# A change to a kernel

A Trainium2 kernel in raw Bass. Each change is traced through the code before it is run; then its result is given, and at the end why.

## The inputs

From the reference program:

~~~python
D_MODEL = 1024
BATCH = 1
SEQ = 512
DEPTH = 1
MEM_LEN = 256
POOL_WINDOWS = (2, 4, 8, 16)
POOL_GROUPS = 4
POOL_GROUP_DIM = D_MODEL // 8
POOL_DIM = POOL_GROUPS * POOL_GROUP_DIM
MLA_HEADS = 8
QK_NOPE_DIM = 128
QK_ROPE_DIM = 64
V_HEAD_DIM = 128
Q_LORA_RANK = 384
KV_LORA_RANK = 256
MLA_V_DIM = MLA_HEADS * V_HEAD_DIM
ROPE_THETA = 10000.0
Q_BLOCK = 128
XATTN_HEADS = 4
XATTN_HEAD_DIM = 128
XATTN_DIM = XATTN_HEADS * XATTN_HEAD_DIM
N_BRANCHES = 3
IN_SPLIT_SIZES = (POOL_DIM, Q_LORA_RANK, KV_LORA_RANK, QK_ROPE_DIM, XATTN_DIM, N_BRANCHES * D_MODEL)
D_IN = sum(IN_SPLIT_SIZES)
N_GROUPS = 4
EXPERTS_PER_GROUP = 8
N_EXPERTS = N_GROUPS * EXPERTS_PER_GROUP
TOP_K = 2
D_EXPERT = D_MODEL // 4
MOE_BLOCK = 128
RMS_EPS = 1e-6
NEG_INF = -1e30
DEPTH_2 = 2
HEAD_DIM = 64
A_Q_HEADS = 8
A_KV_HEADS = 2
WINDOW = 128
B_HEADS = 8
WIN_ROWS = 8
WIN_COLS = 16
QCOLS = 16
KCOLS = QCOLS + WIN_COLS
C_Q_HEADS = 8
C_KV_HEADS = 2
A_Q = A_Q_HEADS * HEAD_DIM
BRANCH_WIDTH = A_Q
def setup_inputs(seed=0):
    out = dict(first_inputs(seed))
    for name, value in second_inputs(seed + 1).items():
        if name != "x":
            out[name + "_2"] = value
    return out
def setup_inputs(seed=0):
    import zlib
    import numpy as np
    out = dict(_drawn_inputs(seed))
    spreads = {}
    factors = {'gate_b': 3.481,
     'q_norm_g': 3.494,
     'mem_norm_g': 3.924,
     'b_router_group': 5.914,
     'b_router_expert': 4.364,
     'ffn1_norm_2': 4.73,
     'mix_norm_2': 8.0,
     'sink_a_2': 8.0,
     'rpb_b_2': 6.037,
     'qnorm_c_2': 8.0,
     'knorm_c_2': 8.0,
     'ffn2_norm_2': 4.974,
     'final_norm_2': 2.728}
    for name, (base, spread) in spreads.items():
        noise = np.random.default_rng([zlib.crc32(name.encode()), seed]).standard_normal(out[name].shape)
        drawn = base * np.exp(spread * noise) if base else spread * noise
        out[name] = __import__('jax').numpy.asarray(drawn.astype(out[name].dtype))
    for name, factor in factors.items():
        out[name] = (out[name] * factor).astype(out[name].dtype)
    return out
~~~

## The kernel

This version passes the check below. Parts that the changes do not touch are left out, as marked.

~~~python
import math
from contextlib import ExitStack, contextmanager
import numpy as np
import concourse.bass as bass
from concourse import mybir
F32 = mybir.dt.float32
F32R = mybir.dt.float32r
I32 = mybir.dt.int32
ALU = mybir.AluOpType
ACT = mybir.ActivationFunctionType
AX = mybir.AxisListType
P = 128
D = 1024
DC = D // P
SEQ = 512
META = 16
L = SEQ + META
MEM = 256
HALF = L // 2
BANK = 512
N_ACC = 4
EPS = 1e-6
NEG = -1e30
GRID_W = 64
WIN_COLS = 16
PANEL = 8
# ... lines 27 to 30 left out
EXPERTS = 32
# ... lines 32 to 34 left out
MLA_PAIRS = 4
BRANCH_CHUNKS = 4
O4 = 8
# ... lines 38 to 44 stand in the diff
_at = 0
for _name, _n in (("ident", P), ("ones", P), ("pairs", P), ("rot64", P), ("rot32", P),
                  ("eps", 1), ("falling", PER_GROUP), ("invf", 1), ("causal", SEQ), ("rising", 16), ("rows_of", EXPERTS), ("steps", 25), ("count", P), ("ids", 16), ("w_row", 3), ("before", P), ("band", 400 + 272 + 144),
# ... lines 48 to 52 left out
G1 = {}
# ... lines 54 to 56 left out
    G1[_name] = _at
# ... lines 58 to 65 left out
class Tally:
# ... lines 67 to 70 left out
    def now(self, name):
        value = self.n.get(name, 0)
        for register, per in self.open:
            if per.get(name, 0):
                value = register * per[name] + value
        return value
    def next(self, name, k=1):
        self.n[name] = self.n.get(name, 0) + k
        return self.now(name)
    def half(self, name, plus):
# ... lines 81 to 84 left out
    def acc(self, b=None):
        if b is None:
            b, self.turn = self.turn, (self.turn + 1) % N_ACC
        return b, self.next(("acc", b))
    @contextmanager
    def loop(self, eng, times, first=0, **per):
        per = {(("acc", int(k[3:])) if k.startswith("acc") else k): v for k, v in per.items()}
        assert per["panel"] % 2 == 0, "a loop's body takes panels from both slots alike"
        before = dict(self.n)
        self.turn = first
        with eng.Fori(0, times) as i:
            self.open.append((i, per))
            yield i
            self.open.pop()
        did_all = {k: self.n.get(k, 0) - before.get(k, 0) for k in set(self.n) | set(before)}
        wrong = {k: did for k, did in did_all.items() if did not in (0, per.get(k, 0))}
        assert not wrong, f"the body of a loop counts {wrong}"
        for k, did in did_all.items():
            if did:
                self.n[k] = before.get(k, 0) + did * times
def flat(ap):
    return ap.rearrange("p a b -> p (a b)")
# ... lines 107 to 110 left out
MERGE4 = dict(panel=6, acc0=2, acc1=2, acc2=2, acc3=2, gate=4)
MERGE8 = dict(panel=8, acc0=2, acc1=2, acc2=2, acc3=2, gate=4)
# ... lines 113 to 127 left out
E_COLS = PANEL * P
W_COLS = 2 * E_COLS
PARTS = 3
class Step:
    def __init__(self, M, scores, lo, hi, turns, values, scale, mode="plain", table=None, head=None,
                 opens=False, closes=False, to=None, sink=None):
        self.M, self.scores, self.lo, self.hi, self.turns, self.values = M, scores, lo, hi, turns, values
# ... lines 135 to 153 left out
def build(nc, mem, x, meta, positions, tables, g1, g2, tab, w8, w11, wexp, y, rows_in, rows_out):
# ... lines 155 to 157 left out
    def sem(name):
        return ctx.enter_context(nc.semaphore(name))
    with ctx:
        X = sb("X", [P, DC, L])
        at = nc.sbuf_base
        h_hi = sb("h_hi", [P, DC, L], F32R)
        e_h_hi = nc.alloc_sbuf_tensor_at("e_h_hi", [P, 2 * W_COLS], F32, offset=at)
        at = nc.sbuf_base
        h_lo = sb("h_lo", [P, DC, L], F32R)
        e_h_lo = nc.alloc_sbuf_tensor_at("e_h_lo", [P, 2 * W_COLS], F32, offset=at)
        at = nc.sbuf_base
        hid_hi = sb("hid_hi", [P, HID, L], F32R)
# ... lines 170 to 176 stand in the diff
        w_hi = sb("w_hi", [P, 2, WIDE * P], F32R)
        e_w_hi = nc.alloc_sbuf_tensor_at("e_w_hi", [P, W_COLS], F32, offset=at)
        at = nc.sbuf_base
        w_lo = sb("w_lo", [P, 2, WIDE * P], F32R)
        e_w_lo = nc.alloc_sbuf_tensor_at("e_w_lo", [P, W_COLS], F32, offset=at)
        qb = sb("qb", [P, 4, L])
        kb = sb("kb", [P, 2, L])
        vb = sb("vb", [P, 2, 5, P])
        s_all = sb("s_all", [P, 4 * BANK])
        s_sb = s_all[:, 0:(AHEAD + 1) * 5 * P].rearrange("p (a c) -> p a c", c=5 * P)
        p_all = sb("p_all", [P, 2 * 2 * 3 * P])
        pT = p_all[:, 0:2 * 5 * P].rearrange("p (a b c) -> p a b c", a=2, b=5)
        t32 = sb("t32", [P, 3, L])
        cs = sb("cs", [P, 2, L])
        aux = sb("aux", [P, 2, 864])
        masks = sb("masks", [P, COLUMNS["band"][1]])
        const = sb("const", [P, RESIDENT])
        p1 = sb("p1", [P, N_G1])
# ... lines 195 to 200 left out
        ps = ctx.enter_context(nc.psum_tensor("ps", [P, 2 * N_ACC, BANK], F32))
        def table(name):
            return const[:, COLUMNS[name][0]:COLUMNS[name][0] + COLUMNS[name][1]]
        ident, ones, pairs = table("ident"), table("ones"), table("pairs")
        route_at = COLUMNS["rising"][0]
        n_route = COLUMNS["before"][0] + P - route_at
        def route_table(name):
# ... lines 208 to 217 stand in the diff
        raw_in = [sem(f"raw_in{i}") for i in range(2)]
        hi_done = sem("hi_done")
        lo_done = sem("lo_done")
        acc_full = [sem(f"acc_full{i}") for i in range(N_ACC)]
        acc_free = [sem(f"acc_free{i}") for i in range(N_ACC)]
        src_ready = sem("src_ready")
        squares = sem("squares")
        sums_ready = sem("sums_ready")
        normed_chunk = sem("normed_chunk")
        normed_hi = sem("normed_hi")
        h_ready = sem("h_ready")
        q_ready = sem("q_ready")
        raw_q = sem("raw_q")
# ... lines 231 to 241 left out
        gate_ready = sem("gate_ready")
        gate_used = sem("gate_used")
# ... lines 244 to 276 left out
        def acc(b, n):
            return ps[:, 2 * b:2 * b + 2, 0:HALF] if n == L else ps[:, 2 * b, 0:n]
# ... lines 279 to 379 left out
        def stretch(tile, at, n=E_COLS):
# ... lines 381 to 415 left out
        def _(pe):
# ... lines 417 to 423 left out
            def take(b=None):
                b, k = T.acc(b)
                pe.wait_ge(acc_free[b], k)
                return b
# ... lines 428 to 449 left out
            def h_all(n):
                return [h(k, n) for k in range(DC)]
            def norm_sum(n, src=None):
                pe.wait_ge(sums_ready, T.next("sums"))
                b = take()
                src = merged[:, 0, :] if src is None else src
                for bank, at, m in halves(n):
                    ins = pe.matmul(ps[:, 2 * b + bank, 0:m], ones, src[:, at:at + m], start=True, stop=True)
                ins.then_inc(acc_full[b], 1)
# ... lines 459 to 464 left out
            def linear(n, acts, ready=None):
                slot = panel()
                product(take(), n, [w(slot, k) for k in range(len(acts))], acts, ready)
# ... lines 468 to 579 left out
            def merge(n, o_at, deep, written=None):
                chunks = 2 * BRANCH_CHUNKS if deep else BRANCH_CHUNKS
                acts = [pair(hid_hi, hid_lo, o_at + k, n) for k in range(chunks)]
                written = written or (acc_free[ACC_O], T.now(("acc", ACC_O)) + 1)
                with T.loop(pe, 2, **(MERGE8 if deep else MERGE4)):
                    for two in range(2):
                        if deep:
                            for one in range(2):
                                linear(n, h_all(n))
                                pe.wait_ge(*written)
                                linear(n, acts)
                        else:
                            for one in range(2):
                                linear(n, h_all(n))
                            pe.wait_ge(*written)
                            slot = panel()
                            for one in range(2):
                                product(take(), n, [w(slot, 4 * one + k) for k in range(4)], acts)
            def out_proj(n):
                ready = (merged_ready, T.now("merged"))
                T.next("merged", DC)
                for d in range(DC):
                    ready = ready if d == 0 else None
                    linear(n, [pair(hid_hi, hid_lo, k, n) for k in range(DC)], ready)
            def normed():
# ... lines 605 to 621 stand in the diff
                attention(mem_steps())
            mem_written = (acc_free[ACC_O], T.now(("acc", ACC_O)) + 1)
# ... lines 624 to 633 left out
            pe.wait_ge(h_ready, T.now("h"))
# ... lines 635 to 835 left out
            def mixer():
                ready = normed()
                tiles = token_tiles(True)
                for kind in "abc":
# ... lines 840 to 856 left out
                    else:
# ... lines 858 to 864 left out
                        def query_sums(j):
# ... lines 866 to 874 left out
                            ins.then_inc(acc_full[b], 1)
# ... lines 876 to 884 left out
                        for j in range(4):
# ... lines 886 to 889 left out
                            small(rot_q if kind == "c" else rot, t32[:, (j + 1) % 3, :], L, ACC_O if j == 3 else None)
                        pe.wait_ge(q_ready, T.next("q"))
                        paired_attention(grouped_pairs(kind), GROUPED_A if kind == "a" else GROUPED_C,
# ... lines 893 to 899 stand in the diff
                mixer()
                ffn()
            norm_sum(L)
        @block.scalar
        def _(act):
            T = Tally()
            def split(m, count, width=PANEL):
                slot = m % 2
                act.wait_ge(raw_in[slot], 16 * count + 16)
                act.activation(w_hi[:, slot, 0:width * P], raw[:, slot, 0:width * P], ACT.Copy).then_inc(hi_done, 1)
            def full(b=None):
                b, k = T.acc(b)
                act.wait_ge(acc_full[b], k)
                return b, k
            def last_of_panel(b=None, then=PANEL):
                b, k = full(b)
                T.next("panel")
                split(T.n["panel"] + 1, T.half("panel", 1), then)
                return b, k
            def root(b, out, n, of):
                act.activation(out, acc(b, n), ACT.Sqrt, bias=table("eps"), scale=1.0 / of).then_inc(acc_free[b], 1)
            def norm(n, n_squares=0, src=None, of=D, to_h=False, to=None):
                if n_squares:
                    act.wait_ge(src_ready, T.next("src"))
                    for c in range(n_squares):
                        act.activation(merged[:, c, 0:n], src(c), ACT.Square).then_inc(squares, 1)
                b, k = full()
                root(b, as_acc(t32[:, 1, 0:n], n) if to is None else to, n, of)
                if to_h:
                    for c in range(DC):
                        act.wait_ge(normed_chunk, T.next("normed"))
                        act.activation(h_hi[:, c, 0:n], t32[:, 2 * (c % 2), 0:n], ACT.Copy).then_inc(normed_hi, 1)
# ... lines 932 to 960 left out
            def paired_attention(pairs, shape):
                base, turned = T.now("p_max"), T.now("p_turned")
                def exp(t, h):
# ... lines 964 to 972 left out
                    else:
                        act.activation(out, out, ACT.Exp, bias=top, scale=-1.0, accum_out=total).then_inc(p_exp, 1)
                def keep(t):
# ... lines 976 to 979 left out
                    src = turned_of(shape, 1)[:, 0:n * P].rearrange("p (m q) -> p m q", q=P)[:, :, 0:s.M]
                    act.activation(out, src, ACT.Copy).then_inc(p_copied[1], 1)
                def keep_inverse(t):
                    n = BANK if pairs[t].to != "meta" else pairs[t].M
                    full(ACC_O)
                    act.activation(spread[:, 0:n], ps[:, 2 * ACC_O + 1, 0:n], ACT.Copy).then_inc(p_spread, 1)
# ... lines 986 to 992 left out
                    if t and pairs[t - 1].closes:
                        keep_inverse(t - 1)
# ... lines 995 to 1030 stand in the diff
                T.acc()
                attention(mem_steps())
            act.wait_ge(src_ready, T.next("src"))
            for i in range(2):
                act.activation(cs[:, i, 0:SEQ], cs[:, i, 0:SEQ], ACT.Sin).then_inc(trig_ready, 1)
            several(3)
            T.acc()
            several(2)
# ... lines 1039 to 1045 stand in the diff
                last_of_panel()
                T.acc()
                for _ in range(2):
                    full()
                    last_of_panel()
                for _ in range(2):
# ... lines 1052 to 1063 stand in the diff
            norm(SEQ, to_h=True)
            full()
            T.next("panel")
# ... lines 1067 to 1070 left out
            for t in range(4):
                full(t)
                act.activation(h_rows[t], acc_flat(t), ACT.Copy).then_inc(acc_free[t], 1)
                act.drain().then_inc(h_rows_ready, 1)
            T.acc()
            T.acc()
            def keep_rows(s):
# ... lines 1078 to 1080 left out
                act.activation(y_rows[s % 2], acc_flat(2), ACT.Copy).then_inc(y_row, 1)
# ... lines 1082 to 1216 left out
        def _(ve):
            T = Tally()
            def full(b=None):
                b, k = T.acc(b)
                ve.wait_ge(acc_full[b], k)
                return b, k
            def skip(b=None):
                return T.acc(b)
            def settle():
                ve.drain()
            def rows(ap, n):
                return as_acc(ap, n)
            def two_parts(hi, lo, value, signal):
                ve.tensor_scalar(hi, value, 1.0, None, ALU.mult)
                settle()
                ve.tensor_tensor(lo, value, hi.bitcast(F32), ALU.subtract).then_inc(signal, 1)
            def norm_tail(n, src, gain, chunks, write):
                b, k = skip()
                ve.wait_ge(acc_free[b], k + 1)
                ve.reciprocal(t32[:, 1, 0:n], t32[:, 1, 0:n])
                settle()
                for c in range(chunks):
                    write(c, src(c), p_of(gain, c), t32[:, 1, 0:n])
            def p_of(gain, c):
                tile, at = gain
                return tile[:, at + c:at + c + 1]
            def to_parts(hi, lo, n):
                def write(c, v, g, r):
                    y = t32[:, 2 * (c % 2), 0:n]
                    ve.scalar_tensor_tensor(y, v, g, r, ALU.mult, ALU.mult)
                    settle()
                    two_parts(hi(c), lo(c), y, h_ready)
                return write
# ... lines 1250 to 1254 left out
                ve.tensor_tensor(total, total, tmp, ALU.add)
            def norm_of_summed(n, src, gain, write, layer=None):
                ve.drain().then_inc(sums_ready, 1)
                if layer is not None:
                    ve.wait_ge(layer_in, layer)
                norm_tail(n, src, gain, DC, write)
            def norm(n, src, gain, write, chunks=DC):
                ve.drain().then_inc(src_ready, 1)
                base = T.now("squares")
                T.next("squares", chunks)
                for c in range(1, chunks):
                    if c > 1:
                        settle()
                    ve.wait_ge(squares, base + (c + 1))
                    ins = ve.tensor_tensor(merged[:, 0, 0:n], merged[:, 0, 0:n], merged[:, c, 0:n], ALU.add)
                ins.then_inc(sums_ready, 1)
                norm_tail(n, src, gain, chunks, write)
            def sum_squares(total, tmp, parts):
                ve.tensor_tensor(total, parts[0], parts[0], ALU.mult)
                for part in parts[1:]:
                    ve.tensor_tensor(tmp, part, part, ALU.mult)
                    settle()
                    ve.tensor_tensor(total, total, tmp, ALU.add)
                    settle()
            def small_tail(b, k, r, src, gain, at, chunks):
# ... lines 1280 to 1282 left out
                write = to_parts(lambda c: hid_hi[:, at + c, 0:SEQ], lambda c: hid_lo[:, at + c, 0:SEQ], SEQ)
                for c in range(chunks):
                    write(c, src[:, c, 0:SEQ], p_of(gain, c), r)
# ... lines 1286 to 1291 stand in the diff
            def scaled_raw(out, use=None):
                scaled(out, use)
                ve.drain().then_inc(raw_q, 1)
# ... lines 1295 to 1299 left out
            def copy_raw(out, n):
                copy(out, n)
                ve.drain().then_inc(raw_q, 1)
# ... lines 1303 to 1311 left out
            def turned_part(tmp, n, b=None):
                b, k = full(b)
                ve.tensor_tensor(rows(tmp, n), acc(b, n), rows(cs[:, 1, 0:n], n), ALU.mult).then_inc(acc_free[b], 1)
# ... lines 1315 to 1320 left out
            def attention(steps, kind, base=0):
                def first(t):
# ... lines 1323 to 1351 left out
                def finish(s):
# ... lines 1353 to 1356 left out
                    src = o[:, 0:BANK].rearrange("p (c q) -> p c q", c=1)
# ... lines 1358 to 1368 left out
            def paired_attention(pairs, shape, where, begun=None, later=None):
# ... lines 1370 to 1394 left out
                def keep(t):
# ... lines 1396 to 1399 left out
                    src = turned_of(shape, 0)[:, 0:n * P].rearrange("p (m q) -> p m q", q=P)[:, :, 0:s.M]
# ... lines 1401 to 1408 left out
                def finish(t):
                    settle()
                    at, src = where(pairs[t].to)
# ... lines 1412 to 1434 left out
                finish(last)
                settle()
# ... lines 1437 to 1450 stand in the diff
                        return b, k, T.now("gate")
                    def up(d, g):
                        settle()
                        b, k = full()
                        ve.wait_ge(gate_ready, g[2])
                        tmp = t32[:, 2, 0:n]
                        ve.tensor_tensor(rows(tmp, n), acc(b, n), rows(s_sb[:, d % 2, 0:n], n), ALU.mult)\
                          .then_inc(acc_free[b], 1)
                        settle()
                        at = (slice(None), bass.ds(i * 4 + d, 1), slice(0, n))
                        tmp = t32[:, 2:3, 0:n]
                        ve.tensor_tensor(merged[at], merged[at], tmp, ALU.add).then_inc(gate_used, 1)
                        if into:
                            settle()
                            two_parts(hid_hi[at], hid_lo[at], merged[at], merged_ready)
                    for two in range(2):
                        if deep:
                            for one in range(2):
                                up(2 * two + one, gate(2 * two + one))
                        else:
                            g = [gate(2 * two), gate(2 * two + 1)]
                            for one in range(2):
                                up(2 * two + one, g[one])
            def add_to_x(n, d, factor=1.0, cols=slice(0, L), b=None):
                b, k = full(b)
                x_d = X[:, bass.ds(d, 1), cols]
                if n == L:
                    x_d, src = x_d.rearrange("p o (a c) -> p (o a) c", a=2), acc(b, n)
                else:
                    src = ps[:, 2 * b:2 * b + 1, 0:n]
# ... lines 1481 to 1484 left out
            def x_seq(c):
# ... lines 1486 to 1488 left out
            def route():
# ... lines 1490 to 1497 left out
                D = s_sb[:, 1, 0:per * EXPERTS]
# ... lines 1499 to 1593 left out
                two = both.rearrange("p (s n) -> p s n", s=2)
# ... lines 1595 to 1621 left out
            def h_parts(n):
                def lo_part(c, use):
                    ve.wait_ge(normed_hi, use)
                    ve.tensor_tensor(h_lo[:, c, 0:n], t32[:, 2 * (c % 2), 0:n], h_hi[:, c, 0:n].bitcast(F32),
                                     ALU.subtract).then_inc(h_ready, 1)
                uses = {}
                def write(c, v, g, r):
                    ve.scalar_tensor_tensor(t32[:, 2 * (c % 2), 0:n], v, g, r, ALU.mult, ALU.mult)\
                      .then_inc(normed_chunk, 1)
                    uses[c] = T.next("normed")
                    if c:
                        lo_part(c - 1, uses[c - 1])
                        settle()
                    if c == DC - 1:
                        lo_part(c, uses[c])
                return write
            for s in acc_free:
                ve.sem_inc(s, 1)
            ve.sem_inc(gate_used, 2)
# ... lines 1641 to 1715 stand in the diff
            ve.tensor_tensor(qb[:, 3, 0:SEQ], qb[:, 3, 0:SEQ], t32[:, 2, 0:SEQ], ALU.add).then_inc(sums_ready, 1)
            b_q, k_q = skip()
# ... lines 1718 to 1724 stand in the diff
            with T.loop(ve, MLA_PAIRS, **MLA_LOOP) as g:
                copy_raw(t32[:, 2, 0:SEQ], SEQ)
                for half in range(2):
# ... lines 1728 to 1732 left out
                ve.drain().then_inc(q_ready, 1)
                for half in range(2):
                    copy_raw(t32[:, half, 0:SEQ], SEQ)
                for half in range(2):
                    b, k = full()
                    ve.tensor_copy(vb[:, half, 0:4, :], ps[:, 2 * b, :].rearrange("p (t c) -> p t c", c=P))\
                      .then_inc(acc_free[b], 1)
                attention(mla_steps(), "mla", g)
# ... lines 1741 to 1747 stand in the diff
                    ve.tensor_tensor(a[:, lag:SEQ], src[:, lag:SEQ], src[:, 0:SEQ - lag], ALU.add)
                    ve.tensor_copy(a[:, 0:lag], src[:, 0:lag])
                    settle()
                    src, a, c, lag = a, c, a, 2 * lag
                ve.tensor_scalar(a[:, w - 1:SEQ], src[:, w - 1:SEQ], 1.0 / w, None, ALU.mult)
                for t in range(w - 1):
                    ve.tensor_scalar(a[:, t:t + 1], src[:, t:t + 1], 1.0 / (t + 1), None, ALU.mult)
                settle()
                ve.tensor_tensor(a, a, u, ALU.subtract)
# ... lines 1757 to 1763 stand in the diff
                ve.tensor_scalar(y_g, acc(b, SEQ), p_of((p1, G1["pool_scale"]), g), None, ALU.mult)
# ... lines 1765 to 1771 stand in the diff
                add_square(SEQ, X[:, d:d + 1, META:L])
            ve.tensor_scalar(ident_r, ident, 1.0, None, ALU.mult).then_inc(ident_ready, 1)
            norm_of_summed(SEQ, x_seq, (p1, G1["ffn"]), h_parts(SEQ))
            ve.wait_ge(route_in, 16)
            ve.drain().then_inc(moe_go, 1)
# ... lines 1777 to 1806 left out
            for t in range(4):
                first, second = picked[0][t], picked[1][t]
# ... lines 1809 to 1828 left out
            def ffn(gain):
                for g in range(GROUPS):
                    T.turn = 0
                    def unit(j, c, first=False):
                        use = full()
# ... lines 1834 to 1868 left out
            def mixer():
# ... lines 1870 to 1874 left out
                for kind in "abc":
# ... lines 1876 to 1919 left out
                    if kind == "a":
                        use = full()
# ... lines 1922 to 1933 left out
                    else:
# ... lines 1935 to 1951 left out
                        ve.drain().then_inc(q_ready, 1)
# ... lines 1953 to 1955 left out
                    def chunks(to):
# ... lines 1957 to 1960 left out
                    def values():
                        copy_values(ACC_O)
                        ve.drain().then_inc(q_ready, 1)
                    def last_queries():
# ... lines 1965 to 1969 left out
                        ve.tensor_copy(qm.rearrange("p (a c) -> p a c", c=META), qb[:, 0:4, 0:META]).then_inc(q_ready, 1)
# ... lines 1971 to 1974 left out
                ve.memset(merged[:, 0, :], EPS * D / P)
                for d in range(DC):
# ... lines 1977 to 1983 stand in the diff
            ve.tensor_tensor(both, final, first, ALU.mult)
            ve.tensor_tensor(weight, final, final, ALU.mult)
# ... lines 1986 to 1988 left out
            for b in range(N_ACC):
# ... lines 1990 to 1995 left out
                ve.drain().then_inc(src_ready, 1)
            for c in range(DC):
                h = t32[:, 2 * (c % 2), :]
                ve.tensor_scalar(h[:, 0:META], X[:, c, 0:META], first[:, c:c + 1], None, ALU.mult)
                ve.tensor_scalar(h[:, META:L], X[:, c, META:L], both[:, c:c + 1], None, ALU.mult).then_inc(normed_chunk, 1)
# ... lines 2001 to 2003 left out
                ve.wait_ge(squares, T.next("squares"))
# ... lines 2005 to 2094 left out
                            several(DC, WIDE)
            low_part(PANEL)
            low_part(PANEL)
# ... lines 2098 to 2107 stand in the diff
                name = "w%d" % width
                at = T.now(name)
                T.next(name)
                src = (w8 if width == PANEL else w11)[bass.ds(at, 1), :, :].rearrange("a p n -> (a p) n")
                sp.dma_start(raw[:, m % 2, 0:width * P], src).then_inc(raw_in[m % 2], 16)
# ... lines 2113 to 2117 left out
            def e_load(n, i):
                if n > 1:
                    sp.wait_ge(*e_used(n - 2, i))
                for e in range(2):
                    sp.dma_start(e_w[n % 2][e][i], wexp[PARTS * (2 * n + e) + i, :, :]).then_inc(e_in[n % 2][PARTS * e + i], 16)
            sp.wait_ge(moe_go, 1)
            for i in range(PARTS):
                e_load(0, i)
            for t in range(4):
                sp.wait_ge(h_rows_ready, t + 1)
                sp.dma_start(rows_in[P * t:P * (t + 1), :], h_rows[t]).then_inc(rows_sent, 16)
# ... lines 2129 to 2162 left out
    at = 0
# ... lines 2164 to 2172 left out
        at, n = COLUMNS[name]
# ... lines 2174 to 2199 left out
    after = np.where(p[None, :] <= p[:, None], 0, NEG)
    put("causal", np.concatenate([np.zeros((P, SEQ - P)), after], axis=1))
    before = np.where(p[None, :] >= p[:, None], 0, NEG)
# ... lines 2203 to 2210 left out
    col = np.where(tok >= META, (tok - META) % GRID_W, tok).astype(np.float32)
    ang_a = tok.astype(np.float32)[None, :] * inv_a[p % 32][:, None]
    ang_c = np.where((p % 64 < 32)[:, None], row[None, :], col[None, :]) * inv_c[p % 16][:, None]
    for name, ang in (("a", ang_a), ("c", ang_c)):
# ... lines 2215 to 2218 left out
    out, deep = [], []
# ... lines 2220 to 2222 left out
        out.append(panels_of([b for one in lists for b in one]))
    def merge(gate_w, gate_at, up, deep_up):
        for d in range(0, DC, 2):
            if deep_up:
                for e in (d, d + 1):
                    panel(cols(gate_w, gate_at + P * e, DC))
                    panel(cols(up, P * e, DC))
            else:
                panel(cols(gate_w, gate_at + P * d, DC))
                panel(cols(gate_w, gate_at + P * (d + 1), DC))
                panel(cols(up, P * d, 4), cols(up, P * (d + 1), 4))
# ... lines 2234 to 2280 left out
        at = {"a": 0, "b": 768, "c": 2304}
        gates = 3072
        for n, kind in enumerate("abc"):
# ... lines 2284 to 2310 left out
    g1 = np.concatenate([
        columns(a["mix_norm_g"][0], a["q_norm_g"][0], a["kv_norm_g"][0], a["mem_norm_g"][0], a["ffn_norm_g"][0],
                a["final_norm_g"], a["final_norm_2"], a["ffn1_norm_2"][0], a["pool_scale"][0], a["gate_b"][0].reshape(-1)),
        np.tile(np.concatenate([a["b_router_group"][0], a["b_router_expert"][0]])[None, :], (P, 1))], axis=1)
    g2 = []
    tab = []
    which = []
    for b in (0, 1, 3):
        row, col, key_row, key_col = (v.reshape([-1 if i == at else 1 for at in range(4)]) for i, v in enumerate((
            np.arange(8), WIN_COLS * b + np.arange(WIN_COLS), np.arange(8), BLOCK_FROM[b] + np.arange(KEY_COLS))))
# ... lines 2321 to 2323 left out
        at = np.where(seen, (2 * WIN_COLS - 1) * (key_row - row + 7) + off, 15 * (2 * WIN_COLS - 1))
        at = np.broadcast_to(at, (8, WIN_COLS, 8, KEY_COLS)).reshape(P, BLOCK_KEYS)
        which.append(np.concatenate([at, np.full((P, META), 15 * (2 * WIN_COLS - 1) + 1)], axis=1))
    which = np.concatenate(which, axis=1)
# ... lines 2328 to 2361 left out
~~~

## The check

Each version is built for the chip and then run in the instruction-level simulator with its race detector on. The run must end, and the outputs must be finite and agree with the reference within bounds. A version can fail by a data race, a semaphore race, a deadlock, NaN or inf, wrong values, a read of memory that it has not written, or a refusal by the build. The simulator fills memory that was never written with NaN and refuses most reads of bytes that still belong to an earlier tile.

## Change 1, to the kernel above

~~~diff
--- before.py
+++ after.py
@@ -38,7 +38,7 @@
 MEM_O = 4
 HID = 13
 PI_IN = 3.1415925
-CONST_INS = 7 * 16
+REST_INS = 3 * 16
 ACC_T, ACC_O = 2, 3
 AHEAD = 2
 COLUMNS = {}
@@ -170,7 +170,7 @@
         e_hid_hi = nc.alloc_sbuf_tensor_at("e_hid_hi", [P, PARTS * W_COLS], F32, offset=at)
         at = nc.sbuf_base
         hid_lo = sb("hid_lo", [P, HID, L], F32R)
-        e_hid_lo = nc.alloc_sbuf_tensor_at("e_hid_lo", [P, PARTS * W_COLS], F32, offset=at)
+        e_hid_lo = nc.alloc_sbuf_tensor_at("e_hid_lo", [P, HID * L], F32, offset=at)
         merged = sb("merged", [P, DC, L])
         raw = sb("raw", [P, 2, WIDE * P])
         at = nc.sbuf_base
@@ -208,10 +208,18 @@
             at = COLUMNS[name][0] - route_at
             return masks[:, at:at + COLUMNS[name][1]]
         kr = aux[:, 0, 0:SEQ]
+        x_root, mem_root = aux[:, 1, 0:SEQ], aux[:, 0, 0:MEM]
+        x_squares, mem_squares = e_hid_lo[:, 4 * L:4 * L + DC * SEQ], e_hid_hi[:, 4 * L:4 * L + DC * MEM]
+        mem_raw = qb[:, :, :].rearrange("p a c -> p (a c)")
+        hid4_hi = hid_hi[:, 0:4, :].rearrange("p a c -> p (a c)")
+        hid4_lo = hid_lo[:, 0:4, :].rearrange("p a c -> p (a c)")
         aux_flat = flat(aux[:, :, :])
         vb_flat = vb[:, :, :, :].rearrange("p a b c -> p (a b c)")
         qm = aux_flat[:, META_QUERIES:META_QUERIES + 4 * META]
         const_in = sem("const_in")
+        x_in = [sem(f"x_in{i}") for i in range(2)]
+        mem_in = sem("mem_in")
+        rest_in = sem("rest_in")
         layer_in = sem("layer_in")
         table_in = sem("table_in")
         tab_in = [sem(f"tab_in{i}") for i in range(2)]
@@ -605,17 +613,21 @@
                 base = T.now("h")
                 T.next("h", DC)
                 return (h_ready, base)
-            norm_sum(MEM)
-            norm_sum(SEQ)
-            x_normed = (h_ready, T.next("h", DC))
-            T.next("h", DC)
+            for first, n, of in ((0, SEQ, x_squares), (DC, MEM, mem_squares)):
+                b = take()
+                for c in range(DC):
+                    pe.wait_ge(squares, first + c + 1)
+                    ins = pe.matmul(ps[:, 2 * b, 0:n], ones, of[:, n * c:n * (c + 1)], start=c == 0, stop=c == DC - 1)
+                ins.then_inc(acc_full[b], 1)
+            x_written, mem_parts = (h_ready, 0), (h_ready, DC)
+            T.next("h", 2 * DC)
             mn = [(flat(hid_hi[:, 0:4, :])[:, MEM * k:MEM * (k + 1)], flat(hid_lo[:, 0:4, :])[:, MEM * k:MEM * (k + 1)])
                   for k in range(DC)]
             tiles = token_tiles(False)
             with T.loop(pe, 2, **MEM_LOOP):
                 for hd in range(2):
-                    linear(SEQ, h_all(SEQ), x_normed if hd == 0 else None)
-                    linear(MEM, mn)
+                    linear(SEQ, h_all(SEQ), x_written if hd == 0 else None)
+                    linear(MEM, mn, mem_parts if hd == 0 else None)
                     linear(MEM, mn)
                 for hd in range(2):
                     turn_values(t32[:, hd, :], tiles[:2])
@@ -893,7 +905,7 @@
                                          lambda: turn_values(aux_flat, tiles, ACC_O))
                     merge(L, O4, False, (parts_ready, T.now("parts")))
                 out_proj(L)
-            pe.wait_ge(const_in, CONST_INS)
+            pe.wait_ge(const_in, 2 * 16)
             T.next("squares", 3 * DC)
             with T.loop(pe, LAYERS, **LAYER_LOOP):
                 ffn()
@@ -995,36 +1007,55 @@
                 keep_inverse(len(pairs) - 1)
                 T.next("p_max", 2 * len(pairs))
                 T.next("p_turned", 2 * len(pairs))
-            def merge(n, deep):
-                def gate(d):
-                    b, k = last_of_panel()
-                    act.wait_ge(gate_used, T.next("gate"))
-                    act.wait_ge(acc_free[b], k + 1)
-                    act.activation(s_sb[:, d % 2, 0:n], t32[:, d % 2, 0:n], ACT.Sigmoid).then_inc(gate_ready, 1)
-                with T.loop(act, 2, **(MERGE8 if deep else MERGE4)):
+            def merge(n, deep, branch=None):
+                with T.loop(act, 2, **(MERGE8 if deep else MERGE4)) as i:
+                    def gate(d):
+                        b, k = last_of_panel()
+                        act.wait_ge(gate_used, T.next("gate"))
+                        act.wait_ge(acc_free[b], k + 1)
+                        if branch is None:
+                            act.activation(s_sb[:, d % 2, 0:n], t32[:, d % 2, 0:n], ACT.Sigmoid).then_inc(gate_ready, 1)
+                        else:
+                            col = G1["gate_b"] + DC * branch + d
+                            act.activation(s_sb[:, d % 2, 0:n], t32[:, d % 2, 0:n], ACT.Sigmoid,
+                                           bias=p1[:, bass.ds(i * 4 + col, 1)]).then_inc(gate_ready, 1)
                     for two in range(2):
                         if deep:
                             for one in range(2):
-                                gate(one)
+                                gate(2 * two + one)
                                 last_of_panel()
                         else:
                             for one in range(2):
-                                gate(one)
+                                gate(2 * two + one)
                             full()
                             last_of_panel()
             def several(n, then=PANEL):
                 for _ in range(n):
                     last_of_panel(then=then)
+            act.dma_start(p1[:, :], g1).then_inc(const_in, 16)
             act.dma_start(const[:, :], tables[:, 0:RESIDENT]).then_inc(const_in, 16)
-            act.dma_start(p1[:, :], g1).then_inc(const_in, 16)
             causal = COLUMNS["causal"][0]
-            act.dma_start(masks[:, 0:SEQ], tables[:, causal:causal + SEQ]).then_inc(const_in, 16)
-            split(0, 0)
+            act.dma_start(cs[:, 0, 0:SEQ].bitcast(I32), positions.to_broadcast([P, SEQ])).then_inc(rest_in, 16)
+            act.dma_start(masks[:, 0:SEQ], tables[:, causal:causal + SEQ]).then_inc(rest_in, 16)
+            act.wait_ge(const_in, 2 * 16)
+            for c in range(DC):
+                if c % 4 == 0:
+                    act.wait_ge(x_in[c // 4], 16)
+                act.activation(x_squares[:, SEQ * c:SEQ * (c + 1)], X[:, c, META:L], ACT.Square).then_inc(squares, 1)
+                act.wait_ge(normed_chunk, T.next("normed"))
+                act.activation(h_hi[:, c, 0:SEQ], t32[:, 2 * (c % 2), 0:SEQ], ACT.Copy).then_inc(normed_hi, 1)
+            act.wait_ge(mem_in, 16)
+            for c in range(DC):
+                act.activation(mem_squares[:, MEM * c:MEM * (c + 1)], mem_raw[:, MEM * c:MEM * (c + 1)], ACT.Square).then_inc(squares, 1)
+                if c == 1:
+                    split(0, 0)
             split(1, 0)
-            act.wait_ge(const_in, CONST_INS)
-            mem_raw = qb[:, :, :].rearrange("p a c -> p (a c)")
-            norm(MEM, DC, lambda c: mem_raw[:, MEM * c:MEM * (c + 1)])
-            norm(SEQ, DC, lambda c: X[:, c, META:L], to_h=True)
+            for c in range(DC):
+                act.wait_ge(normed_chunk, T.next("normed"))
+                act.activation(hid4_hi[:, MEM * c:MEM * (c + 1)], t32[:, 2 * (c % 2), 0:MEM], ACT.Copy).then_inc(normed_hi, 1)
+            for out, n in ((x_root, SEQ), (mem_root, MEM)):
+                b, k = full()
+                root(b, out, n, D)
             with T.loop(act, 2, **MEM_LOOP):
                 several(6)
                 T.acc()
@@ -1039,7 +1070,7 @@
             norm(SEQ, of=256)
             several(1)
             norm(SEQ, of=384, to=s_sb[:, 2, 0:SEQ])
-            merge(SEQ, False)
+            merge(SEQ, False, 2)
             with T.loop(act, MLA_PAIRS, **MLA_LOOP):
                 last_of_panel()
                 full()
@@ -1052,12 +1083,12 @@
                     T.acc()
                 attention(mla_steps())
             several(4)
-            merge(SEQ, True)
+            merge(SEQ, True, 1)
             act.dma_start(masks[:, 0:n_route], tables[:, route_at:route_at + n_route]).then_inc(route_in, 16)
             for g in range(3):
                 T.acc()
             last_of_panel()
-            merge(SEQ, False)
+            merge(SEQ, False, 0)
             several(7)
             full()
             T.next("panel")
@@ -1286,6 +1317,12 @@
             def copy(out, n, b=None):
                 b, k = full(b)
                 ve.tensor_copy(rows(out, n), acc(b, n)).then_inc(acc_free[b], 1)
+            def scaled_x(out, use=None):
+                b, k = use or full()
+                ve.tensor_tensor(out, acc(b, SEQ), x_root, ALU.mult).then_inc(acc_free[b], 1)
+            def scaled_mem(out):
+                b, k = full()
+                ve.tensor_tensor(out, acc(b, MEM), mem_root, ALU.mult).then_inc(acc_free[b], 1)
             def scaled(out, use=None):
                 b, k = use or full()
                 ve.tensor_tensor(rows(out, L), acc(b, L), rows(inverse, L), ALU.mult).then_inc(acc_free[b], 1)
@@ -1437,14 +1474,12 @@
                 for name in ("p_scores", "p_turned", "p_exp"):
                     T.next(name, 2 * len(pairs))
                 T.next("p_spread", len(closed))
-            def merge(n, deep, bias, branch, into):
+            def merge(n, deep, first, into):
                 with T.loop(ve, 2, **(MERGE8 if deep else MERGE4)) as i:
                     def gate(d):
                         b, k = full()
-                        if bias:
-                            col = G1["gate_b"] + DC * branch
-                            ve.tensor_scalar(t32[:, d % 2, 0:n], acc(b, n), p1[:, bass.ds(i * 4 + (col + d), 1)], None,
-                                             ALU.add).then_inc(acc_free[b], 1)
+                        if first:
+                            scaled_x(t32[:, d % 2, 0:n], (b, k))
                         else:
                             scaled(t32[:, d % 2, 0:n], (b, k))
                         T.next("gate")
@@ -1641,75 +1676,84 @@
             ve.memset(s_all[:, :], 0.0)
             ve.memset(weigh[:, :], 1.0)
             ve.memset(q_root[:, :], 1.0)
-            ve.memset(aux[:, 1, :], 0.0)
-            ve.wait_ge(const_in, CONST_INS)
-            mem_raw = qb[:, :, :].rearrange("p a c -> p (a c)")
-            hid4_hi = hid_hi[:, 0:4, :].rearrange("p a c -> p (a c)")
-            hid4_lo = hid_lo[:, 0:4, :].rearrange("p a c -> p (a c)")
-            norm(MEM, lambda c: mem_raw[:, MEM * c:MEM * (c + 1)], (p1, G1["mem"]),
-                 to_parts(lambda c: hid4_hi[:, MEM * c:MEM * (c + 1)],
-                          lambda c: hid4_lo[:, MEM * c:MEM * (c + 1)], MEM))
-            norm(SEQ, x_seq, (p1, G1["mix"]), h_parts(SEQ))
+            ve.memset(merged[:, :, :], 0.0)
+            ve.wait_ge(const_in, 2 * 16)
+            def parts_of(n, src, gain, hi, lo, in_):
+                def lo_part(c):
+                    ve.wait_ge(normed_hi, uses[c])
+                    ve.tensor_tensor(lo(c), t32[:, 2 * (c % 2), 0:n], hi(c).bitcast(F32), ALU.subtract).then_inc(h_ready, 1)
+                uses = []
+                for c in range(DC):
+                    if c in in_:
+                        ve.wait_ge(in_[c], 16)
+                    ve.tensor_scalar(t32[:, 2 * (c % 2), 0:n], src(c), p_of(gain, c), None, ALU.mult).then_inc(normed_chunk, 1)
+                    uses.append(T.next("normed"))
+                    if c:
+                        lo_part(c - 1)
+                        settle()
+                lo_part(DC - 1)
+            parts_of(SEQ, x_seq, (p1, G1["mix"]), lambda c: h_hi[:, c, 0:SEQ], lambda c: h_lo[:, c, 0:SEQ],
+                     {0: x_in[0], 4: x_in[1]})
             settle()
-            ve.memset(merged[:, :, :], 0.0)
+            parts_of(MEM, lambda c: mem_raw[:, MEM * c:MEM * (c + 1)], (p1, G1["mem"]),
+                     lambda c: hid4_hi[:, MEM * c:MEM * (c + 1)], lambda c: hid4_lo[:, MEM * c:MEM * (c + 1)], {0: mem_in})
+            for root in (x_root, mem_root):
+                b, k = skip()
+                ve.wait_ge(acc_free[b], k + 1)
+                ve.reciprocal(root, root)
+            ve.wait_ge(rest_in, REST_INS)
             big, two_pi = 1.5 * 2.0 ** 23, 2 * math.pi
             c1 = 6.28125
             c2 = float(np.float32(np.round((two_pi - c1) * 2 ** 21) / 2 ** 21))
             c3 = two_pi - c1 - c2
             ang, turns, r = t32[:, 0, 0:SEQ], t32[:, 1, 0:SEQ], t32[:, 2, 0:SEQ]
+            settle()
             ve.tensor_copy(ang, cs[:, 0, 0:SEQ].bitcast(I32))
             settle()
             ve.tensor_scalar(ang, ang, table("invf"), None, ALU.mult)
             settle()
-            ve.tensor_scalar(turns, ang, 1.0 / two_pi, None, ALU.mult)
-            settle()
-            ve.tensor_scalar(turns, turns, big, None, ALU.add)
+            ve.tensor_scalar(turns, ang, 1.0 / two_pi, big, ALU.mult, ALU.add)
             settle()
             ve.tensor_scalar(turns, turns, big, None, ALU.subtract)
             settle()
             for part in (c1, c2, c3):
                 ve.scalar_tensor_tensor(ang, turns, -part, ang, ALU.mult, ALU.add)
                 settle()
-            for out, shift in ((0, math.pi / 2), (1, 0.0)):
-                ve.tensor_scalar(r, ang, shift, None, ALU.add)
-                settle()
-                ve.tensor_scalar(turns, r, math.pi, -two_pi, ALU.is_gt, ALU.mult)
-                settle()
-                ve.tensor_tensor(r, r, turns, ALU.add)
-                settle()
-                ve.tensor_scalar(turns, r, -math.pi, two_pi, ALU.is_lt, ALU.mult)
-                settle()
-                ve.tensor_tensor(r, r, turns, ALU.add)
-                settle()
-                ve.tensor_scalar(cs[:, out, 0:SEQ], r, PI_IN, -PI_IN, ALU.min, ALU.max)
-                settle()
+            ve.tensor_scalar(cs[:, 1, 0:SEQ], ang, PI_IN, -PI_IN, ALU.min, ALU.max)
+            ve.tensor_scalar(turns, ang, math.pi / 2, -two_pi, ALU.is_gt, ALU.mult)
+            settle()
+            ve.scalar_tensor_tensor(r, turns, math.pi / 2, ang, ALU.add, ALU.add)
+            settle()
+            ve.tensor_scalar(cs[:, 0, 0:SEQ], r, PI_IN, -PI_IN, ALU.min, ALU.max)
+            settle()
             ve.drain().then_inc(src_ready, 1)
             with T.loop(ve, 2, **MEM_LOOP) as g:
                 for hd in range(2):
-                    copy(qb[:, hd, 0:SEQ], SEQ)
-                    copy(kb[:, hd, 0:MEM], MEM)
-                    copy_raw(t32[:, hd, 0:MEM], MEM)
+                    scaled_x(qb[:, hd, 0:SEQ])
+                    scaled_mem(kb[:, hd, 0:MEM])
+                    scaled_mem(t32[:, hd, 0:MEM])
+                    ve.drain().then_inc(raw_q, 1)
                 for hd in range(2):
                     b, k = full()
                     ve.tensor_copy(vb[:, hd, 0:2, :], ps[:, 2 * b, 0:2 * P].rearrange("p (t c) -> p t c", c=P))\
                       .then_inc(acc_free[b], 1)
                 ve.drain().then_inc(q_ready, 1)
                 attention(mem_steps(), "mem", g)
-            copy(s_sb[:, 0, 0:SEQ], SEQ)
+            scaled_x(s_sb[:, 0, 0:SEQ])
             ve.drain().then_inc(raw_q, 1)
             for c in range(2):
-                copy(kb[:, c, 0:SEQ], SEQ)
+                scaled_x(kb[:, c, 0:SEQ])
             settle()
             sum_squares(t32[:, 0, 0:SEQ], t32[:, 1, 0:SEQ], [kb[:, c, 0:SEQ] for c in range(2)])
             ve.drain().then_inc(sums_ready, 1)
             ve.wait_ge(trig_ready, 2)
             rotated(s_sb[:, 0, 0:SEQ], s_sb[:, 1, 0:SEQ], SEQ, [(slice(0, P), kr)])
             for c in range(2):
-                copy(qb[:, c, 0:SEQ], SEQ)
+                scaled_x(qb[:, c, 0:SEQ])
             settle()
             sum_squares(qb[:, 3, 0:SEQ], t32[:, 2, 0:SEQ], [qb[:, c, 0:SEQ] for c in range(2)])
             b_kv, k_kv = skip()
-            copy(qb[:, 2, 0:SEQ], SEQ)
+            scaled_x(qb[:, 2, 0:SEQ])
             settle()
             ve.tensor_tensor(t32[:, 2, 0:SEQ], qb[:, 2, 0:SEQ], qb[:, 2, 0:SEQ], ALU.mult)
             settle()
@@ -1718,7 +1762,7 @@
             small_tail(b_kv, k_kv, t32[:, 1, 0:SEQ], kb, (p1, G1["kv"]), 11, 2)
             small_tail(b_q, k_q, s_sb[:, 2, 0:SEQ], qb, (p1, G1["q"]), 8, 3)
             settle()
-            merge(SEQ, False, True, 2, False)
+            merge(SEQ, False, True, False)
             settle()
             ve.memset(qb[64:128, 2, :], 0.0)
             ve.memset(qb[0:64, 3, :], 0.0)
@@ -1741,7 +1785,7 @@
             for g in range(4):
                 w = 2 << g
                 u, a, c = qb[:, g, 0:SEQ], t32[:, 0, 0:SEQ], t32[:, 1, 0:SEQ]
-                copy(u, SEQ)
+                scaled_x(u)
                 settle()
                 src, lag = u, 1
                 while lag < w:
@@ -1757,7 +1801,7 @@
                 settle()
                 two_parts(hid_hi[:, O4 + g, 0:SEQ], hid_lo[:, O4 + g, 0:SEQ], a, h_ready)
                 settle()
-            merge(SEQ, True, True, 1, False)
+            merge(SEQ, True, True, False)
             for g in range(4):
                 b, k = full()
                 y_g = t32[:, 0, 0:SEQ]
@@ -1765,7 +1809,7 @@
                 settle()
                 two_parts(hid_hi[:, O4 + g, 0:SEQ], hid_lo[:, O4 + g, 0:SEQ], y_g, acc_free[b])
                 settle()
-            merge(SEQ, False, True, 0, True)
+            merge(SEQ, False, True, True)
             ve.memset(merged[:, 0, :], 0.0)
             for d in range(DC):
                 add_to_x(SEQ, d, cols=slice(META, L))
@@ -1977,7 +2021,7 @@
                     add_to_x(L, d)
                     next_chunk(d, (p2, G2["ffn2"]))
             def continue_with(kind):
-                merge(L, False, False, 0, kind == "c")
+                merge(L, False, False, kind == "c")
             both, weight = share[:, 0:DC], sinks[:, 0:DC]
             final, first = p1[:, G1["final"]:G1["final"] + DC], p1[:, G1["ffn1"]:G1["ffn1"] + DC]
             settle()
@@ -2098,10 +2142,11 @@
         @block.sync
         def _(sp):
             T = Tally()
-            sp.dma_start(X[:, :, META:L], x).then_inc(const_in, 16)
-            sp.dma_start(X[:, :, 0:META], meta).then_inc(const_in, 16)
-            sp.dma_start(flat(qb[:, :, :])[:, 0:DC * MEM], mem).then_inc(const_in, 16)
-            sp.dma_start(cs[:, 0, 0:SEQ].bitcast(I32), positions.to_broadcast([P, SEQ])).then_inc(const_in, 16)
+            for half in range(2):
+                chunks = slice(DC // 2 * half, DC // 2 * (half + 1))
+                sp.dma_start(X[:, chunks, META:L], x[:, chunks, :]).then_inc(x_in[half], 16)
+            sp.dma_start(mem_raw[:, 0:DC * MEM], mem).then_inc(mem_in, 16)
+            sp.dma_start(X[:, :, 0:META], meta).then_inc(rest_in, 16)
             def load(width):
                 m = T.n.get("panel", 0)
                 sp.wait_ge(lo_done, T.next("panel"))
~~~

### Trace

1. Hunks, in order.
   - `CONST_INS = 7*16` becomes `REST_INS = 3*16`.
   - `e_hid_lo` widens to `HID * L`.
   - New shared names: `x_root`, `mem_root`, `x_squares`, `mem_squares`, `mem_raw` and `hid4_*`, plus semaphores `x_in[2]`, `mem_in` and `rest_in`.
   - PE: two `norm_sum` calls become eight-step accumulations gated by `squares`; `linear` waits on `x_written` and `mem_parts`; the late `const_in` wait falls to 32.
   - ACT: `merge` applies the gate bias; DMAs are reordered; squares, copies and two roots are written out.
   - VE: `scaled_x` and `scaled_mem` replace copies; `merge` loses its bias; two `norm` calls become `parts_of`; the trig is shortened; the memset of `aux[:, 1, :]` goes.
   - SP: `x` loads in halves, each on its own semaphore.

2. Sizes. `HID * L` = 13*528 = 6864 words, exactly `hid_lo`'s size. `x_squares` spans 2112 to 2112+4096 = 6208, past the old 6144 but inside 6864. `mem_squares` ends at 4160, under 6144. The memory parts use 2048 of the 2112 columns in `hid4_*`, so they end below the squares. `mem_raw` holds 2112 and needs 2048. No overlap or overrun.

3. Load semaphores. `const_in` receives two increments of 16 (`p1`, `const`), and ACT, VE and PE wait for 32. `rest_in` receives `positions`, `masks` and `meta`, which is 48 = `REST_INS`. `x_in[0]`, `x_in[1]` and `mem_in` each carry one DMA and a wait for 16. The Trainium skill says only the full 16 of a DMA means its data has landed, and every wait here asks for the full total. VE waits on `rest_in` before reading `cs`, and its later signals carry that order onward.

4. Do ACT and VE block each other in the new prologue? ACT c=0 waits `x_in[0]`, squares, waits `normed_chunk` 1, copies and raises `normed_hi` to 1. VE c=0 needs only `x_in[0]`, then raises `normed_chunk`. VE c=1 writes `t32[:, 2]`, then `lo_part(0)` waits `normed_hi` 1. VE c=2 rewrites `t32[:, 0]` after `lo_part(0)` and a `settle()`. At c=7 the count is 8. Memory then takes 9 to 16 on both engines, since each tallies `T.next("normed")`. `split(0, 0)` and `split(1, 0)` wait only for raw panels. No cycle appears.

5. PE sums. X takes bank pair 0 and waits `squares` 1..8. Memory takes pair 1 and waits 9..16. ACT issues all X squares before memory squares, so the values match. Each group has `start` at c=0 and `stop` at c=7 in its own bank. The `ones` operand is ordered through `squares`, which ACT raises only after `const_in` 32. ACT's two `full()` and VE's two `skip()` calls use pairs 0 and 1 in that order. VE waits `acc_free[b]` for 2: one initial increment plus ACT's root. The roots are therefore ready before `reciprocal`.

6. `h_ready`: X raises 1..8 and memory 9..16. `x_written` begins at 0, `mem_parts` at 8, and PE tallies 16. The `sums` tally loses two on PE and two on VE. `src` loses two on VE and two on ACT, so the trig signal is now 1 on both sides. `raw_q` still rises once per `hd`. These tallies balance.

7. Algebra. The factor 1/rms is per token, so multiplying product columns by `x_root` is valid. Queries, rope key, kv, q, pooled input and gates all receive it, and the memory products receive `mem_root`. The gate bias follows the scaling: column `i*4 + gate_b + DC*branch + d`, with d = 0..3 from `2*two + one`. The branches 2, 1, 0 match the earlier order. For cosine, ang > π/2 subtracts 2π, otherwise 0, then adds π/2, which lands in range.

8. Do the roots live long enough? `mem_root` lies under `kr`, which is written only after the memory loop. `x_root` must last to the final gate in `aux[:, 1]`. Lines that might use that half, or the dropped zeros, are left out, so nothing is concluded there.

9. The `squares` tally on VE remains. The old VE `norm` ran `base = T.now("squares")` and `T.next("squares", chunks)`, so two calls left VE's tally at 16. ACT raised the semaphore 16 times. PE records `T.next("squares", 3 * DC)` = 24, which is 16 plus one further group of eight. That further group has a consumer in VE, in the transition to the second stack: `ve.wait_ge(squares, T.next("squares"))` inside `for c in range(DC)`. The old values there were 17 to 24.

10. In the new VE stream, `parts_of` advances only `normed`. No replacing line advances `squares`; the PE waits use literal values and belong to PE's own `Tally`. ACT still raises `squares` 16 times in the prologue. So the transition waits become 1, 2, ..., 8 while the semaphore already stands at 16. At c=0 the wait asks for 1 and passes at once; at c=7 it asks for 8 and also passes. None waits for ACT's third group of squares.

11. Can something else close this? The wait exists so that VE may touch what ACT has just squared. `normed_chunk` runs from VE to ACT, the wrong direction. A `normed_hi` wait could cover the copy of a chunk, and its square too if ACT issues that first, but none for these chunks is seen before this wait. The Trainium skill describes engines as independent streams synchronised only through semaphores, so program position gives no order. The lines just around this wait are left out, so the exact operand is unseen. PE's 24 confirms that the wait should have stood at 17 to 24.

12. Forecast. The build should accept the kernel, and the prologue looks ordered; its riskiest access, PE reading `x_squares`, is closed by `pe.wait_ge(squares, first + c + 1)`. The fault that ranks first is the stale VE tally. Eight waits in the transition are already satisfied, leaving VE's access unordered against ACT's squares, which the race detector should report as a data race. Wrong values would be the consequence if it were not reported. The unseen uses of `aux[:, 1]` rank lower.

Verdict before the run: it fails with a data race (chance of passing: 17 in 100).

### Result

The version failed with a data race.

~~~text
RaceCondition: Single-core race (core 0)
READ(kb) without proper synchronization with prior op WRITE(kb) which is Activation instruction #317, but this READ is only synchronized with Activation instructions through #313.
Prior Instruction I-12476 : ACT Activation wait:S[src_ready]>=2 out=[dt.float32@kb_set:[[1056, 128], [1, 528]]] in=[dt.float32@X_set:[[4224, 128], [1, 528]], 0, 1, 0] func=ActivationFunctionType.Square  update:S[squares]++1
Current Instruction I-15912 : DVE TensorTensor wait:S[squares]>=1 out=[dt.float32@merged_set:[[4224, 128], [1, 16]]] in=[dt.float32@merged_set:[[4224, 128], [1, 16]], dt.float32@kb_set:[[1056, 128], [1, 16]]] op=AluOpType.add 
~~~

## Trying a fix

Steps 9 and 10 found this fault. I-12476 is the `Square` by ACT that writes `kb`; I-15912 is the DVE add that reads it behind `squares` >= 1, where 17 is due, so it is ordered only through Activation #313, not #317. Two groups of eight must be counted on VE.

~~~diff
--- before.py
+++ after.py
@@ -1702,4 +1702,5 @@
                 ve.wait_ge(acc_free[b], k + 1)
                 ve.reciprocal(root, root)
+            T.next("squares", 2 * DC)
             ve.wait_ge(rest_in, REST_INS)
             big, two_pi = 1.5 * 2.0 ** 23, 2 * math.pi
~~~

The added count starts the transition waits at 17 and ends them at 24, matching the third group of `squares` and the 24 in PE's tally. No instruction or storage is added, so a deadlock is possible only if a later count disagrees or a raised wait closes a cycle. The remaining risk is a second fault that the race hid, in the second stack or in numerical agreement; the reported read comes after the whole first stack, which ran without an earlier report. Chance of passing: 90 in 100.

The patched version read memory that it had not written, or went out of bounds.

~~~text
RuntimeError: Attempt to read data for sbuf tensor aux (id: 28) accessed memory that's partially uninitialized
~~~

### A second try, on top of the first

The first fault is no longer reported; a second one now shows. The message says that a read of `aux` met bytes never written, without naming instruction or columns. `aux` is `[P, 2, 864]`. Change 1 removed `ve.memset(aux[:, 1, :], 0.0)`, which wrote all 864 columns of half 1; its new `x_root` writes only 0 to 511, so 512 to 863 lost their initial value. Step 8 left these dropped zeros open. The reader is likely in a left-out line. A repair can write that half before any use. Restoring the memset beside the other initial ones does so for every reader. It must precede the first `normed_chunk`, since ACT writes `x_root` later; placing it after the root would erase live factors.

~~~diff
--- before.py
+++ after.py
@@ -1678,4 +1678,5 @@
             ve.memset(q_root[:, :], 1.0)
             ve.memset(merged[:, :, :], 0.0)
+            ve.memset(aux[:, 1, :], 0.0)
             ve.wait_ge(const_in, 2 * 16)
             def parts_of(n, src, gain, hi, lo, in_):
~~~

Every column of half 1 is written again before its first use. ACT waits for `normed_chunk` before it computes the root, and VE raises that count after the memset, so the root is neither raced nor erased. No count or space total changes. One risk is a left-out reader that needs zeros in columns 0 to 511, where the reciprocal now remains; another is that the unwritten bytes lie in half 0. Both rank below plain missing initialization. Chance of passing: 86 in 100.

The patched version passed the check.

The run confirms the two lines together; the patched version was not run on a chip. The count cures the race, and the memset the unwritten read. Which line reads the bytes stays unseen. "It must precede the first `normed_chunk`" is too strict: ACT writes `x_root` only after its sixteenth wait on that semaphore. The patch gives up only the removal of that memset; clearing `aux[:, 1, SEQ:]` alone is likely enough.

## Why change 1 failed

The rule, from the code and the first message: a wait protects a read only if its number counts the increment that follows the write. Before change 1, VE's two calls of `norm` each ran `T.next("squares", chunks)`, which kept the transition's waits in step with ACT.

The second fault has its own rule, from the check: a version can fail by a read of memory that it has not written. Before the change a memset wrote all of half 1 of `aux`; the root that took its place fills fewer columns.

A chip could be harmed by the race as well: the Trainium skill's architecture page says engines run in parallel and synchronize only through semaphores, so VE could add stale `kb`.

The trace in hindsight. The forecast was right, by the right cause: steps 9 and 10 decided it, and the printed wait of 1 confirms their count.

Step 4, "VE c=0 needs only `x_in[0]`", is false: `ve.wait_ge(const_in, 2 * 16)` stands before it too. Step 6, "The `sums` tally loses two on PE and two on VE", is false for VE: the removed `norm` calls raise the semaphore `sums_ready` twice but keep no such tally. Step 11, "VE may touch what ACT has just squared", misses the operand: VE reads the square itself, in `kb`.

Step 11 rested on left-out lines, and the message settles that nothing else orders the pair. Step 8 left `aux[:, 1]` open, and step 12 ranked its unseen uses lower. The first try showed a second fault there, hidden by the race. The patched version passes with the root in that half and the memset restored, so the root lasts to the final gate and the initial values past `SEQ` were needed. That any reader needs them to be zeros is not shown.

To carry over. When a change drops calls to a helper that advances a semaphore tally while the semaphore is still raised as often, recount every later wait drawn from that engine's tally against the increments already made. When it drops a memset, check that what replaces it writes all the columns that are read later.
